# A change to a kernel

A Trainium2 kernel in Tile. Each change is traced through the code before it is run; then its result is given, and at the end why.

## The reference

~~~python
import math
import jax, jax.numpy as jnp
from jax import lax
import numpy as np
D_MODEL = 1024
BATCH = 1
SEQ = 1024
DEPTH = 1
DEC_BATCH = 1
DEC_SEQ = 1024
PAST_LEN = 128
D_MIX = D_MODEL
MLA_HEADS = 4
NOPE_DIM = 128
ROPE_DIM = 64
V_DIM = 128
QK_DIM = NOPE_DIM + ROPE_DIM
Q_LORA = 256
KV_LORA = 128
ROPE_THETA = 10000.0
Q_BLOCK = 128
MLA_WIDTH = MLA_HEADS * V_DIM
FOURIER_WIDTH = D_MIX - MLA_WIDTH
F_GROUPS = 8
F_GROUP_DIM = FOURIER_WIDTH // F_GROUPS
D_IN = Q_LORA + KV_LORA + ROPE_DIM + FOURIER_WIDTH
D_FF = int(math.ceil(8 * D_MODEL / 3 / 256) * 256)
N_MOD = 6
EPS = 1e-6
kernel_name = "hybrid_mla_fnet_adaln_encoder"
def rmsnorm(x, g):
    xf = x.astype(jnp.float32)
    y = xf * lax.rsqrt(jnp.mean(xf * xf, axis=-1, keepdims=True) + EPS)
    return (y * g.astype(jnp.float32)).astype(x.dtype)
def rope_tables(seq):
    pos = jnp.arange(seq, dtype=jnp.float32)
    inv = 1.0 / (ROPE_THETA ** (jnp.arange(0, ROPE_DIM, 2, dtype=jnp.float32) / ROPE_DIM))
    ang = pos[:, None] * inv[None, :]
    return jnp.cos(ang), jnp.sin(ang)
def apply_rope(x, cos, sin):
    half = ROPE_DIM // 2
    xf = x.astype(jnp.float32)
    x1, x2 = xf[..., :half], xf[..., half:]
    out = jnp.concatenate([x1 * cos - x2 * sin, x2 * cos + x1 * sin], axis=-1)
    return out.astype(x.dtype)
def mla_group(q_lat, kv_lat, k_pe, g_q_lat, w_uq, g_kv_lat, w_ukv):
    b, s, _ = q_lat.shape
    cos, sin = rope_tables(s)
    q = (rmsnorm(q_lat, g_q_lat) @ w_uq).reshape(b, s, MLA_HEADS, QK_DIM)
    q_nope, q_pe = q[..., :NOPE_DIM], q[..., NOPE_DIM:]
    q_pe = apply_rope(q_pe, cos[:, None, :], sin[:, None, :])
    kv = (rmsnorm(kv_lat, g_kv_lat) @ w_ukv).reshape(b, s, MLA_HEADS, NOPE_DIM + V_DIM)
    k_nope, v = kv[..., :NOPE_DIM], kv[..., NOPE_DIM:]
    k_pe = apply_rope(k_pe, cos, sin)
    scale = 1.0 / math.sqrt(QK_DIM)
    nb = s // Q_BLOCK
    qn = q_nope.reshape(b, nb, Q_BLOCK, MLA_HEADS, NOPE_DIM).transpose(1, 0, 2, 3, 4)
    qp = q_pe.reshape(b, nb, Q_BLOCK, MLA_HEADS, ROPE_DIM).transpose(1, 0, 2, 3, 4)
    def attend(args):
        qn_b, qp_b = args
        sc = (jnp.einsum('bqhd,bkhd->bhqk', qn_b, k_nope)
              + jnp.einsum('bqhr,bkr->bhqk', qp_b, k_pe)).astype(jnp.float32) * scale
        p = jax.nn.softmax(sc, axis=-1).astype(v.dtype)
        return jnp.einsum('bhqk,bkhd->bqhd', p, v)
    o = lax.map(attend, (qn, qp))
    return o.transpose(1, 0, 2, 3, 4).reshape(b, s, MLA_WIDTH)
def fourier_group(f_in, w_four):
    b, s, _ = f_in.shape
    f = f_in.reshape(b, s, F_GROUPS, F_GROUP_DIM).astype(jnp.float32)
    fr = jnp.real(jnp.fft.fft2(f, axes=(1, 3), norm='ortho')).astype(f_in.dtype)
    out = jnp.einsum('bsgc,gcd->bsgd', fr, w_four)
    return out.reshape(b, s, FOURIER_WIDTH)
def layer(x, c, w_ada, b_ada, g_mix, w_in, g_q_lat, w_uq, g_kv_lat, w_ukv, w_four,
          w_out, g_ffn, w_gate, w_up, w_down):
    mod = jax.nn.silu(c) @ w_ada + b_ada
    sh1, sc1, ga1, sh2, sc2, ga2 = [m[:, None, :] for m in jnp.split(mod, N_MOD, axis=-1)]
    h = rmsnorm(x, g_mix) * (1.0 + sc1) + sh1
    z = h @ w_in
    o1 = Q_LORA
    o2 = o1 + KV_LORA
    o3 = o2 + ROPE_DIM
    q_lat, kv_lat, k_pe, f_in = z[..., :o1], z[..., o1:o2], z[..., o2:o3], z[..., o3:]
    y_mla = mla_group(q_lat, kv_lat, k_pe, g_q_lat, w_uq, g_kv_lat, w_ukv)
    y_four = fourier_group(f_in, w_four)
    mix = jnp.concatenate([y_mla, y_four], axis=-1) @ w_out
    x = x + ga1 * mix
    h2 = rmsnorm(x, g_ffn) * (1.0 + sc2) + sh2
    ffn = (jax.nn.silu(h2 @ w_gate) * (h2 @ w_up)) @ w_down
    return x + ga2 * ffn
def setup_inputs(seed: int = 0) -> dict:
    key = jax.random.key(seed)
    ks = jax.random.split(key, 24)
    f32 = jnp.float32
    def nrm(k, shape, fan_in, mult=1.0):
        return jax.random.normal(k, shape, f32) * (mult * fan_in ** -0.5)
    def gain(k, shape):
        return 1.0 + 0.05 * jax.random.normal(k, shape, f32)
    return {
        "x_prompt": jax.random.normal(ks[0], (BATCH, SEQ, D_MODEL), f32),
        "x_sample": jax.random.normal(ks[1], (DEC_BATCH, DEC_SEQ, D_MODEL), f32),
        "c_prompt": jax.random.normal(ks[2], (BATCH, D_MODEL), f32),
        "c_sample": jax.random.normal(ks[3], (DEC_BATCH, D_MODEL), f32),
        "w_ada": nrm(ks[4], (DEPTH, D_MODEL, N_MOD * D_MODEL), D_MODEL, 0.5),
        "b_ada": 0.02 * jax.random.normal(ks[5], (DEPTH, N_MOD * D_MODEL), f32),
        "g_mix": gain(ks[6], (DEPTH, D_MODEL)),
        "w_in": nrm(ks[7], (DEPTH, D_MODEL, D_IN), D_MODEL),
        "g_q_lat": gain(ks[8], (DEPTH, Q_LORA)),
        "w_uq": nrm(ks[9], (DEPTH, Q_LORA, MLA_HEADS * QK_DIM), Q_LORA),
        "g_kv_lat": gain(ks[10], (DEPTH, KV_LORA)),
        "w_ukv": nrm(ks[11], (DEPTH, KV_LORA, MLA_HEADS * (NOPE_DIM + V_DIM)), KV_LORA),
        "w_four": nrm(ks[12], (DEPTH, F_GROUPS, F_GROUP_DIM, F_GROUP_DIM), F_GROUP_DIM),
        "w_out": nrm(ks[13], (DEPTH, D_MIX, D_MODEL), D_MIX),
        "g_ffn": gain(ks[14], (DEPTH, D_MODEL)),
        "w_gate": nrm(ks[15], (DEPTH, D_MODEL, D_FF), D_MODEL),
        "w_up": nrm(ks[16], (DEPTH, D_MODEL, D_FF), D_MODEL),
        "w_down": nrm(ks[17], (DEPTH, D_FF, D_MODEL), D_FF),
        "g_final": gain(ks[18], (D_MODEL,)),
    }
def reference(x_prompt, x_sample, c_prompt, c_sample, w_ada, b_ada, g_mix, w_in, g_q_lat,
              w_uq, g_kv_lat, w_ukv, w_four, w_out, g_ffn, w_gate, w_up, w_down, g_final):
    def trunk(x, c):
        for l in range(DEPTH):
            x = layer(x, c, w_ada[l], b_ada[l], g_mix[l], w_in[l], g_q_lat[l], w_uq[l],
                      g_kv_lat[l], w_ukv[l], w_four[l], w_out[l], g_ffn[l], w_gate[l],
                      w_up[l], w_down[l])
        return rmsnorm(x, g_final)
    y_prompt = trunk(x_prompt, c_prompt)
    y_sample = trunk(x_sample, c_sample)
    return (y_prompt, y_sample)
_drawn_inputs = setup_inputs
def setup_inputs(seed=0):
    import zlib
    import numpy as np
    out = dict(_drawn_inputs(seed))
    spreads = {}
    factors = {'b_ada': 2.799,
     'g_mix': 6.41,
     'g_q_lat': 8.0,
     'w_uq': 3.144,
     'g_kv_lat': 8.0,
     'g_ffn': 3.898}
    for name, (base, spread) in spreads.items():
        noise = np.random.default_rng([zlib.crc32(name.encode()), seed]).standard_normal(out[name].shape)
        drawn = base * np.exp(spread * noise) if base else spread * noise
        out[name] = __import__('jax').numpy.asarray(drawn.astype(out[name].dtype))
    for name, factor in factors.items():
        out[name] = (out[name] * factor).astype(out[name].dtype)
    return out
~~~

## The kernel

This version passes the check below. Parts that the changes do not touch are left out, as marked.

~~~python
import functools
import math
from contextlib import ExitStack
import numpy as np
import concourse.bass as bass
import concourse.tile as tile
from concourse import mybir
from concourse.masks import make_identity
from concourse._compat import with_exitstack
F32 = mybir.dt.float32
F32R = mybir.dt.float32r
BF16 = mybir.dt.bfloat16
# ... lines 13 to 15 left out
PSUM = bass.MemoryType.PSUM
DRAM = bass.MemoryType.DRAM
P = 128
D = 1024
N = 1024
NC = D // P
# ... lines 22 to 25 left out
QL = 256
KVL = 128
# ... lines 28 to 33 left out
NF = FF // P
EPS = 1e-6
SCALE = 1.0 / math.sqrt(NOPE + ROPE)
NCOS = 256
NNYQ = 24
NZC = NCOS + NNYQ
NZS = 256
NCS = NZC + NZS
NY2 = 2 * NNYQ
ZOW = 4
NTE = 258
NT = 514
@with_exitstack
def hybrid_encoder_kernel(ctx: ExitStack, tc: tile.TileContext, a: dict):
    nc = tc.nc
    here = {}
    def rd(t):
        return t.bitcast(F32)
    def split(hi, lo, src):
        here["a"] = nc.scalar.copy(hi, src).ins
        here["v"] = nc.vector.tensor_tensor(out=lo, in0=src, in1=rd(hi), op=ALU.subtract).ins
# ... lines 55 to 57 left out
    def behind():
        st = ExitStack()
        st.enter_context(tc.issue_after(here["a"]))
        st.enter_context(tc.issue_after(here["v"]))
        return st
    def mm3(out, lh, ll, rh, rl, first, last, cont=False):
        nc.tensor.matmul(out, lh, rh, start=first, stop=False, skip_group_check=cont)
        nc.tensor.matmul(out, lh, rl, start=False, stop=False, skip_group_check=cont)
        nc.tensor.matmul(out, ll, rh, start=False, stop=last, skip_group_check=cont)
    const = ctx.enter_context(tc.tile_pool(name="const", bufs=1))
    tiny = ctx.enter_context(tc.tile_pool(name="tiny", bufs=4))
    dram = ctx.enter_context(tc.tile_pool(name="dram", bufs=1, space=DRAM))
    ident = const.tile([P, P], F32, name="ident")
    make_identity(nc, ident)
    identr = const.tile([P, P], F32R, name="identr")
# ... lines 73 to 79 stand in the diff
        v = tiny.tile([P, 2], F32, name="rs_v")[:, :n]
        y = tiny.tile([P, 2], F32, name="rs_y")[:, :n]
        w = tiny.tile([P, 2], F32, name="rs_w")[:, :n]
        r = tiny.tile([P, 2], F32, name="rs_r")[:, :n]
        if rest is None:
            nc.gpsimd.tensor_scalar(out=v, in0=ms, scalar1=EPS, scalar2=None, op0=ALU.add)
        else:
            nc.gpsimd.tensor_tensor(out=v, in0=ms, in1=rest, op=ALU.add)
        nc.gpsimd.tensor_tensor(out=y, in0=v, in1=mhalf[:, :n], op=ALU.pow)
        nc.gpsimd.tensor_tensor(out=w, in0=y, in1=y, op=ALU.mult)
        nc.gpsimd.tensor_tensor(out=w, in0=w, in1=v, op=ALU.mult)
        nc.gpsimd.tensor_scalar(out=w, in0=w, scalar1=-0.5, scalar2=1.5, op0=ALU.mult, op1=ALU.add)
        here["p"] = nc.gpsimd.tensor_tensor(out=r, in0=w, in1=y, op=ALU.mult).ins
        return r
    s1 = [const.tile([P, NC], F32, name=f"s1_{s}") for s in range(2)]
    sh1 = [const.tile([P, NC], F32, name=f"sh1_{s}") for s in range(2)]
    s2 = [const.tile([P, NC], F32, name=f"s2_{s}") for s in range(2)]
    sh2 = [const.tile([P, NC], F32, name=f"sh2_{s}") for s in range(2)]
# ... lines 98 to 101 left out
    wm_d = [dram.tile([P, 4, D], F32, name=f"wm_d{s}") for s in range(2)]
    wn_d = dram.tile([NY2, D], F32, name="wn_d")
# ... lines 104 to 106 left out
    fo_d = [dram.tile([N, D], F32, name=f"fo_d{s}") for s in range(2)]
# ... lines 108 to 113 left out
    def sub(out, x, y, eng):
        return eng.tensor_tensor(out=out, in0=x, in1=y, op=ALU.subtract).ins
    def add(out, x, y, eng):
        return eng.tensor_tensor(out=out, in0=x, in1=y, op=ALU.add).ins
    def rows(j, u):
        return slice(512 * u + P * j, 512 * u + P * j + P)
    def mod_vecs(mr, bank, bT, gT, bcol, gi, sv, shv):
        pt = bank().rearrange("p (a b) -> p a b", a=4)
        for c in range(4):
            nc.tensor.transpose(pt[:, c, :], mr[:, c * P : (c + 1) * P], ident)
        for s in range(2):
            for j in range(2):
                nc.vector.tensor_tensor(
                    out=shv[s][:, 4 * j : 4 * j + 4], in0=pt[:, :, 32 * j + s],
                    in1=bT[:, bcol + 4 * j : bcol + 4 * j + 4], op=ALU.add)
                nc.vector.tensor_tensor(
                    out=sv[s][:, 4 * j : 4 * j + 4], in0=pt[:, :, 64 + 32 * j + s],
                    in1=bT[:, bcol + 8 + 4 * j : bcol + 12 + 4 * j], op=ALU.add)
            nc.vector.tensor_scalar(out=sv[s], in0=sv[s], scalar1=1.0, scalar2=None, op0=ALU.add)
            nc.vector.tensor_tensor(out=sv[s], in0=sv[s], in1=gT[:, gi, :], op=ALU.mult)
    zpool = ExitStack()
    zp = zpool.enter_context(tc.tile_pool(name="zp", bufs=1, side="right", reuse_waits="tile"))
    zc = [zp.tile([P, 4, NZC], F32, name=f"zc{s}") for s in range(2)]
    zs = [zp.tile([P, 4, NZS], F32, name=f"zs{s}") for s in range(2)]
    zo = [zp.tile([ZOW, NZC], F32, name="zo"), zp.tile([1, NZC], F32, name="zo1")]
    with ExitStack() as st:
# ... lines 140 to 142 left out
        pp = st.enter_context(tc.tile_pool(name="p1_ps", bufs=8, space=PSUM, reuse_waits="tile"))
        def bank():
            return pp.tile([P, 512], F32, tag="b", name="bank")
# ... lines 146 to 163 left out
        bT = w.tile([P, 48], F32, name="bT")
        gT = w.tile([P, 2, NC], F32, name="gT")
# ... lines 166 to 185 left out
        def mod_row(key):
            mr = stile("modrow")
# ... lines 188 to 231 left out
        def extras():
# ... lines 233 to 252 left out
            mr = mod_row(1)
# ... lines 254 to 303 left out
        def x_load(k):
            s, j = pairs[k]
            st1["x", k] = [xtile() for _ in range(2)]
            for u in range(2):
                nc.sync.dma_start(st1["x", k][u], xs[s][rows(j, u), :])
        def norm(k):
            if ("x", k) not in st1:
                x_load(k)
            ms = tiny.tile([P, 2], F32, name="ms")
            xt = st1["x", k]
            for u in range(2):
                t = xt[u]
                jk = w.tile([P, D], BF16, tag="junk", name="junk", bufs=1)
                nc.scalar.activation(jk, t, AF.Square, scale=1.0 / 32.0, accum_out=ms[:, u : u + 1])
            r = rstd(ms, 2)
            for u in range(2):
                nc.vector.tensor_scalar(out=xt[u], in0=xt[u], scalar1=r[:, u : u + 1], scalar2=None, op0=ALU.mult)
# ... lines 321 to 337 left out
        def evenodd(k):
            hf = st1.pop(("hf", k))
            eo = []
            for i, op in enumerate((ALU.add, ALU.subtract)):
# ... lines 342 to 344 left out
                for g in range(2):
                    gs = slice(4 * g, 4 * g + 4)
                    nc.gpsimd.tensor_tensor(out=f[:, gs], in0=hf[:, gs, 0, :], in1=hf[:, gs, 1, :], op=op)
                    split(fh[:, gs], fl[:, gs], f[:, gs])
                eo.append((fh, fl))
            st1["eo", k] = eo
        def zproj(k, u):
            s, j = pairs[k]
            hh, hl_ = st1["hh", k], st1["hl", k]
            ti = 4 * u + j
            pz = bank()
            for c in range(NC):
                mm3(pz[:, :DZ], hh[:, c, u, :], hl_[:, c, u, :], wz_h[:, c, :], wz_l[:, c, :], c == 0, c == NC - 1)
# ... lines 358 to 365 stand in the diff
            t1 = w.tile([P, 2 * ROPE], F32, tag="t1", name="t1", bufs=2)
            nc.vector.tensor_tensor(out=t1[:, :64], in0=kp, in1=ropec[:, ti, :], op=ALU.mult)
            nc.vector.tensor_tensor(out=t1[:, 64:96], in0=kp[:, 32:], in1=ropes[:, ti, :32], op=ALU.mult)
            nc.vector.tensor_tensor(out=t1[:, 96:], in0=kp[:, :32], in1=ropes[:, ti, 32:], op=ALU.mult)
            for d in range(2):
                nc.gpsimd.tensor_tensor(out=sk[:, 384 + 64 * d : 448 + 64 * d], in0=t1[:, :64], in1=t1[:, 64:], op=ALU.add)
            nc.vector.tensor_scalar(out=sk[:, :QL], in0=pz[:, :QL], scalar1=rz[:, 0:1], scalar2=None, op0=ALU.mult)
            nc.vector.tensor_scalar(out=sk[:, QL : QL + KVL], in0=pz[:, QL : QL + KVL], scalar1=rz[:, 1:2],
                                    scalar2=None, op0=ALU.mult)
            kv = w.tile([P, 2, KVL], F32R, tag="kv", name="kv", bufs=2)
            split(kv[:, 0, :], kv[:, 1, :], sk[:, QL : QL + KVL])
            for i in range(2):
                nc.sync.dma_start(ckv_d[s][i][:, ti, :], rd(kv[:, i, :]))
            st1["sk", k, u] = sk
        def latents(k, u):
            s, j = pairs[k]
            ti = 4 * u + j
            sk = st1.pop(("sk", k, u))
            pl = bank()
            for c in range(4):
                nc.tensor.transpose(pl[:, c * P : (c + 1) * P], sk[:, c * P : (c + 1) * P], ident)
            lh = w.tile([P, 512], F32R, tag="lh", name="lh", bufs=2)
            ll = w.tile([P, 512], F32R, tag="ll", name="ll", bufs=2)
            split(lh, ll, pl)
            for i, t in enumerate((lh, ll)):
                nc.sync.dma_start(lat_d[s][i][:, :, ti * P : ti * P + P], rd(t).rearrange("p (a b) -> p a b", a=4))
        def fourier_in(k, i):
            s, j = pairs[k]
            eo = st1["eo", k]
            n0, n1 = ((0, NZC), (NZC, NCS))[i]
            pc = bank()
# ... lines 397 to 403 stand in the diff
            if i == 1 and j == 0 and s == 1:
                po = bank()
                for c in range(NC):
                    mm3(po[:ZOW, :NZC], zoc[0][:, c, :], zoc[1][:, c, :], wcs_h[:, c, :NZC], wcs_l[:, c, :NZC],
                        c == 0, c == NC - 1)
                nc.vector.tensor_copy(zo[0], po[:ZOW, :NZC])
                nc.sync.dma_start(zo[1], zo[0][2:3, :])
# ... lines 411 to 418 left out
        wuvT = w.tile([P, HEADS, KVL], F32, tag="gah1", name="wuvT")
# ... lines 420 to 443 left out
        mod_vecs(mod_row(0), bank, bT, gT, 0, 0, s1, sh1)
        nc.sync.dma_start(c2, a["c2"])
        wf = []
        for q in range(2):
            wf.append(wada_tile())
# ... lines 449 to 451 left out
        wz_split(4, wz1)
        norm(1)
        nc.sync.dma_start(ropec, a["ropec"])
        nc.sync.dma_start(ropes, a["ropes"])
        for i in range(8):
            prep_wcs(i, wf[i // 4])
        zproj(0, 0)
# ... lines 459 to 487 stand in the diff
        p1b.close()
# ... lines 489 to 505 stand in the diff
        bs = slice(256 * b, 256 * b + 256)
        gs = slice(512 * g, 512 * g + 512)
        pc = tiny.tile([P, 1], F32, name="pc")
        place = nc.gpsimd.tensor_tensor(out=pc, in0=S["rr"], in1=S["rr"], op=ALU.add).ins
        with tc.issue_after(place):
            nc.gpsimd.dma_start(fo_d[s][bs, gs], xs[s][bs, gs], accum_op=ALU.add)
    def half(name):
        return e.tile([P, 512], F32, tag="hv", name=name, bufs=2)
    def load_seq(s, lat):
        ckv = [e.tile([P, 8, KVL], F32R, tag=f"ckv{i}", name=f"ckv{i}", bufs=1) for i in range(2)]
        for i in range(2):
            nc.sync.dma_start(rd(lat[i]), lat_d[s][i][:, 2:4, :])
        for i in range(2):
            nc.sync.dma_start(rd(ckv[i]), ckv_d[s][i])
# ... lines 520 to 550 left out
    def rope_flip(s, b, u, pt):
        sk = S.pop(("sk", s, b, u))
        for h in range(HEADS):
            nc.tensor.transpose(pt[:, h, :], sk[:, h, :], identr)
        qp = qp_tile()
        nc.scalar.copy(qp, rd(pt))
        S["qp", s, b, u] = qp
# ... lines 558 to 566 left out
    def stage3_loads():
# ... lines 568 to 575 left out
        for c in range(2):
            wqr = e.tile([P, 768], F32, tag=f"ckv{c}", name="wqr", bufs=1)
            nc.sync.dma_start(wqr, wq_d[:, c])
            split(wq_h[:, c, 512:768], wq_l[:, c, 512:768], wqr[:, 512:768])
            split(wq_h[:, c, 0:512], wq_l[:, c, 0:512], wqr[:, 0:512])
        qa_tiles()
        nc.sync.dma_start(rc, a["ropec"])
        nc.sync.dma_start(rs, a["ropes"])
        load_seq(0, lat)
        return wq_h, wq_l, rc, rs
    with ExitStack() as st:
        early = st.enter_context(ExitStack())
        wa = early.enter_context(tc.tile_pool(name="p2a", bufs=1, reuse_waits="tile"))
        w = st.enter_context(tc.tile_pool(name="p2", bufs=1, side="right", reuse_waits="tile"))
# ... lines 590 to 596 stand in the diff
        nyn = w.tile([P, 2], F32R, name="nyn")
        nyt = w.tile([P, 512], F32R, name="ny")
        for t, sl in ((nyt, slice(0, 512)), (nyn, slice(512, 514))):
            nc.vector.tensor_scalar(out=t, in0=raws[0, 0][:, sl], scalar1=0.0, scalar2=None, op0=ALU.mult)
        def nyq_split():
            for s in range(2):
                ss = slice(NNYQ * s, NNYQ * s + NNYQ)
                split(zn[0][:, :, ss], zn[1][:, :, ss], zc[s][:, :, NCOS:])
            for i in range(2):
                nc.vector.tensor_copy(zno[i], rd(zn[i][:, 0, :]))
# ... lines 607 to 723 stand in the diff
        nc.sync.dma_start(bT, a["bT"])
        gT = wa.tile([P, 2, NC], F32, name="gT2")
        nc.sync.dma_start(gT, a["gT"])
        chunks = {}
        def mod2(c):
            if c + 3 < NC and c >= 0:
                mod2_load(c + 3)
            if c >= 0:
                if c == 0:
                    chunks["ps"] = bank2()
                wt = chunks.pop(c)
                for j in range(4):
                    nc.tensor.matmul(chunks["ps"][32 * j : 32 * j + 32, :], scT[:, c, :], wt[:, j, :],
                                     start=(c == 0), stop=(c == NC - 1))
        def mod2_load(c):
            chunks[c] = wa.tile([P, 4, 512], F32, tag="wada2", name="wada2", bufs=4)
            nc.sync.dma_start(chunks[c], a["w_ada"][c * P : (c + 1) * P, 3 * D : 3 * D + 2048].rearrange("p (j n) -> p j n", n=512))
# ... lines 741 to 762 stand in the diff
                wq_h, wq_l, rc, rs = stage3_loads()
                with tc.issue_after(here["a"]):
                    nc.scalar.activation(tiny.tile([P, 1], F32, tag="pc", name="warm"), cmask[:, 0:1], AF.Exp)
    P2.close()
    zpool.close()
    tail = ExitStack()
    tl = tail.enter_context(tc.tile_pool(name="p4", bufs=1, side="right", reuse_waits="tile"))
    tl_ps = tail.enter_context(tc.tile_pool(name="p4_ps", bufs=1, space=PSUM, side="right", reuse_waits="tile"))
    wv = [tl.tile([P, HEADS, D], F32R, tag=f"wv{i}", name=f"wv{i}") for i in range(2)]
# ... lines 772 to 775 left out
    def out_load(s, b, u):
        r0 = (2 * b + u) * P
        x2 = tl.tile([P, D], F32, tag="x2", name="x2", bufs=2)
        nc.sync.dma_start(x2, fo_d[s][r0 : r0 + P, :])
# ... lines 780 to 783 left out
        gs = slice(512 * g, 512 * g + 512)
# ... lines 785 to 788 left out
    def norm2(s, b, u, pool, later=False):
# ... lines 790 to 794 left out
        sq = nc.scalar.activation(xn, x2, AF.Square, scale=1.0 / 32.0, accum_out=ms[:, 0:1]).ins
        r = rstd(ms[:, 0:1], 1)
        S["xn", s, b, u] = xn
        def scale():
# ... lines 799 to 826 left out
    with ExitStack() as st:
        w = st.enter_context(tc.tile_pool(name="p3", bufs=1, side="right", reuse_waits="tile"))
        pp = st.enter_context(tc.tile_pool(name="p3_ps", bufs=1, space=PSUM, reuse_waits="tile"))
# ... lines 830 to 869 left out
        def values(s, b, h):
# ... lines 871 to 875 left out
            po = gbank()
# ... lines 877 to 884 left out
        def comb_h(s, c):
            A = e.tile([P, 4, 512], F32, tag="lat00", name="hca")
            B = e.tile([P, 4, 512], F32, tag="lat01", name="hcb")
# ... lines 888 to 896 left out
        def wv_load(s, g):
            gs = slice(512 * g, 512 * g + 512)
            raw4 = (w if s == 0 else e).tile([P, 4, 512], F32, tag=f"lat{1 - s}{g}", name="wvr4")
            for h in range(HEADS):
                raw = raw4[:, h, :]
# ... lines 902 to 940 left out
                        nc.scalar.activation(tiny.tile([P, 1], F32, tag="pc", name="warm"), cmask[:, 0:1], AF.Silu)
# ... lines 942 to 967 left out
    with ExitStack() as st:
        w = st.enter_context(tc.tile_pool(name="p5", bufs=1, reuse_waits="tile"))
        HK = (0, 5, 1, 6, 4, 3, 2)
        HSRC = {0: (0, 0), 1: (4, 0), 3: (4, 1), 4: 0, 5: 1, 6: 2, 2: 3}
# ... lines 972 to 974 left out
        def prep_h(H, s, n):
            raw = {}
            def load(i):
                k = HK[i]
                src = h2_d[s][:, HSRC[k][0] : HSRC[k][0] + 4, 512 * HSRC[k][1] : 512 * HSRC[k][1] + 512] \
# ... lines 980 to 1029 left out
        def norm3(u, jk=None):
# ... lines 1031 to 1033 left out
            if jk is None:
                jk = tl.tile([P, D], BF16, tag="ht", name="jk", bufs=2)
# ... lines 1036 to 1038 left out
            def scale():
# ... lines 1040 to 1100 left out
        pp = st.enter_context(tc.tile_pool(name="p5_ps", bufs=8, space=PSUM, reuse_waits="tile"))
        def bank():
            return pp.tile([P, 512], F32, tag="b", name="bank")
# ... lines 1104 to 1116 left out
        for s in range(2):
# ... lines 1118 to 1187 left out
            A = {}
            late = None
            for n, f in enumerate(order):
                cur, nxt = wts, []
                src = combos(n + 1, s == 0 and n == 0) if n + 1 < NF else None
# ... lines 1193 to 1271 left out
                if n % 2 == 1:
                    late = (n // 2, A)
                    A = {}
# ... lines 1275 to 1284 left out
            def prep_last():
                tags = ("H00", "H01", "H50", "H51", "H10", "H11", "H60", "H61", "H40", "H41", "H30")
                raw = {}
# ... lines 1288 to 1314 left out
            def prod2(ps, k, first, last, hook=None):
                for f in range(NF // 2):
                    if f % 2 == 0:
                        raw2 = w.tile([P, 2, 2, 512], F32, tag=f"X{f // 2 % 2}", name="draw", bufs=1)
                    raw = raw2[:, f % 2]
                    nc.sync.dma_start(raw[:, 0, :], s_d[s][k, f])
                    nc.sync.dma_start(raw[:, 1, :], bsrc(k, f))
                    ah, al = hl(raw[:, 0, :])
                    bh, bl = hl(raw[:, 1, :])
# ... lines 1324 to 1336 left out
            def first_squares(half, t, v):
                m[half, t] = tiny.tile([P, 2], F32, name=f"ms_{half}")
                me[half, t] = tiny.tile([P, 1], F32, name=f"me_{half}")
                jk = val()
# ... lines 1341 to 1347 left out
            def rows_out(v0, v1, half, g, ps, s=s, last_part=last_part):
                rr = {}
                def scale(t):
# ... lines 1351 to 1412 left out
            if s == 1:
                ext = quad("H20")
                for t in range(4):
                    tt = slice(t * P, t * P + P)
                    for f, q in enumerate(held):
                        mm3(Z[t], q[:, 0, tt], q[:, 1, tt], q[:, 2, :], q[:, 3, :], False, f == NF // 2 - 1, True)
# ... lines 1419 to 1421 left out
                    nc.vector.tensor_tensor(out=u2[t], in0=u2[t], in1=gf[:, 512:], op=ALU.mult)
                    for g, v in enumerate((c11[t], u2[t])):
                        nc.vector.tensor_scalar(out=v, in0=v, scalar1=r[:, 0:1], scalar2=None, op0=ALU.mult)
                        nc.sync.dma_start(ys[1][P * t : P * t + P, 512 * g : 512 * g + 512], v)
                break
            def first_combos(f):
                if f == NF // 2 - 2:
                    S["w0"] = combos(0)
            prod2(Z, 2, False, True, hooks(steps, first_combos))
            first_w = [hl(v) for v in S.pop("w0")]
            pending = rows_out(c11, u2, 0, 1, Z)
# ... lines 1433 to 1439 stand in the diff
def _constants():
    slots = _slots()
    f4 = np.float32
    inv = f4(1.0) / (f4(10000.0) ** (np.arange(0, ROPE, 2, dtype=f4) / f4(ROPE)))
    ang = (slots.astype(f4)[:, None] * inv[None, :].astype(f4)).astype(f4)
    c, s = np.cos(ang).astype(f4), np.sin(ang).astype(f4)
    ropec = np.concatenate([c, c], 1).reshape(8, P, ROPE).transpose(1, 0, 2)
    ropes = np.concatenate([-s, s], 1).reshape(8, P, ROPE).transpose(1, 0, 2)
    l = np.arange(32)
    cc = np.arange(GD)
    ch = np.cos(2 * np.pi * cc[:, None] * l[None, :] / GD) / 256.0
    ch[:, 0] *= 0.5
    sh = np.sin(2 * np.pi * cc[:, None] * l[None, :] / GD) / 256.0
    sh[:, 0] = np.cos(np.pi * cc) / 256.0
    c2 = np.zeros((P, P))
# ... lines 1455 to 1479 stand in the diff
    slots = _slots()
    sq = {k: np.asarray(v)[0] for k, v in i.items() if k != "g_final"}
    c = np.stack([sq["c_prompt"], sq["c_sample"]])
    w_in, w_uq, w_ukv, w4 = sq["w_in"], sq["w_uq"], sq["w_ukv"], sq["w_four"]
    uq = w_uq.reshape(QL, HEADS, NOPE + ROPE)
    ukv = w_ukv.reshape(KVL, HEADS, NOPE + VD)
    rev = (GD - np.arange(GD)) % GD
    w4t = np.stack([w4, w4[:, rev, :]], 1).transpose(0, 3, 1, 2).reshape(4, P, 2, GD).transpose(1, 0, 2, 3)
    b = sq["b_ada"]
    bga = np.zeros((P, 512), b.dtype)
    for s in range(2):
        for j, o in enumerate((2 * D, 2 * D + 512, 5 * D, 5 * D + 512)):
            bga[32 * j + s] = b[o : o + 512]
    wgu = np.stack([sq["w_gate"], sq["w_up"]]).reshape(2, NC, P, NF, P).transpose(0, 3, 2, 1, 4)
    r = {
        "x0": sq["x_prompt"][slots], "x1": sq["x_sample"][slots],
# ... lines 1496 to 1524 left out
~~~

## The check

Each version is built for the chip and then run in the instruction-level simulator with its race detector on. The run must end, and the outputs must be finite and agree with the reference within bounds. A version can fail by a data race, a semaphore race, a deadlock, NaN or inf, wrong values, a read of memory that it has not written, or a refusal by the build. The simulator fills memory that was never written with NaN and refuses most reads of bytes that still belong to an earlier tile. Tile gives a tile its slot at its first write; tiles of one tag take their slots in the order in which the code first writes them, while other ready work may be reordered; a deadlock over slots is found when the kernel is built.

## Change 1, to the kernel above

~~~diff
--- before.py
+++ after.py
@@ -73,7 +73,7 @@
     nc.vector.tensor_copy(identr, ident)
     mhalf = const.tile([P, 2], F32, name="mhalf")
     nc.gpsimd.memset(mhalf, -0.5)
-    cmask = const.tile([P, 7], F32, name="cmask")
+    cmask = const.tile([P, 8], F32, name="cmask")
     const.tile([P, 8], F32, name="phase")
     nc.sync.dma_start(cmask, a["cmask"])
     def rstd(ms, n, rest=None):
@@ -358,8 +358,8 @@
             jk = w.tile([P, D], BF16, tag="junk", name="junk", bufs=1)
             mz = tiny.tile([P, 2], F32, name="mz")
             nc.scalar.activation(jk[:, :QL], pz[:, :QL], AF.Square, scale=1.0 / 16.0, accum_out=mz[:, 0:1])
-            nc.scalar.activation(jk[:, QL : QL + KVL], pz[:, QL : QL + KVL], AF.Square, scale=1.0 / math.sqrt(KVL),
-                                 accum_out=mz[:, 1:2])
+            here["sq"] = nc.scalar.activation(jk[:, QL : QL + KVL], pz[:, QL : QL + KVL], AF.Square,
+                                              scale=1.0 / math.sqrt(KVL), accum_out=mz[:, 1:2]).ins
             rz = rstd(mz, 2)
             sk = stile("lat")
             kp = pz[:, QL + KVL : DZ]
@@ -397,7 +397,19 @@
             for c in range(NC):
                 mm3(pc[:, : n1 - n0], eo[i][0][:, c, :], eo[i][1][:, c, :], wcs_h[:, c, n0:n1], wcs_l[:, c, n0:n1],
                     c == 0, c == NC - 1)
-            nc.scalar.copy((zc, zs)[i][s][:, j, :], pc[:, : n1 - n0])
+            z, v = (zc, zs)[i][s], pc[:, : n1 - n0]
+            if j % 2 == 0:
+                if (i, j) == (1, 0):
+                    nc.scalar.activation(z[:, j, :], v, AF.Copy, scale=cmask[:, 7:8])
+                else:
+                    nc.scalar.copy(z[:, j, :], v)
+            else:
+                add(z[:, j, :], z[:, j - 1, :], v, nc.vector)
+                if (i, j) == (0, 1):
+                    nc.vector.scalar_tensor_tensor(out=z[:, j - 1, :], in0=z[:, j - 1, :], scalar=cmask[:, 7:8], in1=v,
+                                                   op0=ALU.mult, op1=ALU.subtract)
+                else:
+                    sub(z[:, j - 1, :], z[:, j - 1, :], v, nc.vector)
             if i == 1 and j == 0:
                 for k in range(2):
                     nc.vector.tensor_copy(zoc[k][:, :, 2 * s : 2 * s + 2], rd(eo[1][k][:, :, 0:2]))
@@ -459,29 +471,40 @@
         evenodd(0)
         nk = len(pairs)
         more = extras()
-        def pair(k):
+        def pair(k, also=None):
+            if k + 2 < nk:
+                x_load(k + 2)
+            if also is not None:
+                also(0)
             if k > 0:
                 zproj(k, 0)
+            if also is not None:
+                with tc.issue_after(here["sq"]):
+                    also(1)
             if k + 1 < nk:
                 flip(k + 1, 0)
                 flip(k + 1, 1)
             next(more, None)
             zproj(k, 1)
-            latents(k, 0)
+            if k < nk - 1:
+                latents(k, 0)
             if k + 1 < nk:
                 flip(k + 1, 2)
                 flip(k + 1, 3)
             if k + 2 < nk:
-                x_load(k + 2)
+                norm(k + 2)
             next(more, None)
             fourier_in(k, 0)
-            latents(k, 1)
+            if k > 0:
+                if k == nk - 1:
+                    latents(k, 0)
+                latents(k, 1)
             next(more, None)
             fourier_in(k, 1)
+            if k == 0:
+                latents(k, 1)
             if k + 1 < nk:
                 evenodd(k + 1)
-            if k + 2 < nk:
-                norm(k + 2)
         for k in range(nk - 1):
             pair(k)
         assert next(more, 1) == 1
@@ -489,17 +512,38 @@
         P2 = ExitStack()
         wr = P2.enter_context(tc.tile_pool(name="praw", bufs=1, side="right", reuse_waits="tile"))
         tb = [[None] * 2, [None] * 2]
+        zh = {}
+        def zsplit(s):
+            z = [[wr.tile([P, 4, NCOS], F32R, tag=f"z{k}{i}", name=f"zh{k}{i}", bufs=1) for i in range(2)]
+                 for k in range(2)]
+            od = [wr.tile([P, NCOS], F32R, tag=f"zo{i}", name=f"zod{i}", bufs=1) for i in range(2)]
+            zh[s] = (z, od)
+            def part(k):
+                src = (zc, zs)[k][s]
+                for c in range(0, 4, 2):
+                    split(z[k][0][:, c : c + 2], z[k][1][:, c : c + 2], src[:, c : c + 2, :NCOS])
+                if k == 0:
+                    for i in range(2):
+                        nc.vector.tensor_copy(od[i], rd(z[0][i][:, 0, :]))
+                    split(od[0][0:1, :], od[1][0:1, :], zo[s][0:1, :NCOS])
+            return part
         def raw_tile(name):
-            return wr.tile([P, NT], F32, tag="raw", name=name, bufs=8)
+            return wr.tile([P, NT], F32, tag="raw", name=name, bufs=5)
+        zpart = zsplit(0)
         raws = {}
         for k, n in enumerate((NT, 512)):
-            for c in range(4):
+            for c in range(2):
                 raws[k, c] = raw_tile("raw")
                 nc.sync.dma_start(raws[k, c][:, :n], a["tcos" if k == 0 else "tsin"][:, c, :])
-        tb[0] = [wr.tile([P, 4, NT], F32R, name=f"tb0{i}") for i in range(2)]
-        pair(nk - 1)
-        for c in range(4):
-            split(tb[0][0][:, c, :], tb[0][1][:, c, :], raws[0, c])
+        raws[2, 0] = raw_tile("raw")
+        nc.sync.dma_start(raws[2, 0][:, :NTE], a["tmid"])
+        tb[0] = [wr.tile([P, 2, NT], F32R, name=f"tb0{i}") for i in range(2)]
+        tm = wr.tile([P, NTE], F32R, name="tm")
+        pair(nk - 1, zpart)
+        with tc.issue_after(here["sq"]):
+            for c in range(2):
+                split(tb[0][0][:, c, :], tb[0][1][:, c, :], raws[0, c])
+            nc.scalar.copy(tm, raws[2, 0][:, :NTE])
     S = {}
     def add_x(i):
         s, b, g = i // 8, i // 2 % 4, i % 2
@@ -590,7 +634,7 @@
         pp = st.enter_context(tc.tile_pool(name="p2_ps", bufs=8, space=PSUM, reuse_waits="tile"))
         def bank2():
             return pp.tile([P, 512], F32, tag="b", name="bank")
-        zh, wms = {}, {}
+        wms = {}
         zn = [wa.tile([P, 4, NY2], F32R, name=f"zn{i}") for i in range(2)]
         zno = [wa.tile([P, NY2], F32R, name=f"zno{i}") for i in range(2)]
         An = [w.tile([P, 2, 2], F32R, name=f"An{i}") for i in range(2)]
@@ -607,117 +651,123 @@
             for s in range(2):
                 ss = slice(NNYQ * s, NNYQ * s + NNYQ)
                 split(zno[0][0:1, ss], zno[1][0:1, ss], zo[s][0:1, NCOS:])
-        def zsplit(s):
-            z = [[wa.tile([P, 4, NCOS], F32R, tag=f"z{k}{i}", name=f"zh{k}{i}", bufs=1) for i in range(2)]
-                 for k in range(2)]
-            od = [wa.tile([P, NCOS], F32R, tag=f"zo{i}", name=f"zod{i}", bufs=1) for i in range(2)]
-            for k, src in enumerate((zc[s], zs[s])):
-                for c in range(0, 4, 2):
-                    split(z[k][0][:, c : c + 2], z[k][1][:, c : c + 2], src[:, c : c + 2, :NCOS])
-            for i in range(2):
-                nc.vector.tensor_copy(od[i], rd(z[0][i][:, 0, :]))
-            split(od[0][0:1, :], od[1][0:1, :], zo[s][0:1, :NCOS])
-            zh[s] = (z, od)
         def dft(s):
             z, od = zh.pop(s)
             A = [w.tile([P, 2, 512], F32R, tag=f"A{i}", name=f"A{i}", bufs=1) for i in range(2)]
             B = [w.tile([P, 2, 512], F32R, tag=f"B{i}", name=f"B{i}", bufs=1) for i in range(2)]
-            for q in (0, 2, 1) if s == 0 else (0, 1):
-                m = NY2 if q == 2 else P
+            pe, po = {}, {}
+            def parts(q):
+                if q == 2:
+                    return zn, zno
                 sl = slice(P * q, P * q + P)
-                pe, po = bank2(), bank2()
-                for c in range(4):
-                    zz = [(zn[i] if q == 2 else z[0][i][:, :, sl])[:, c, :] for i in range(2)]
-                    mm3(pe[:m, :NTE], zz[0], zz[1], tb[0][0][:, c, :NTE], tb[0][1][:, c, :NTE], c == 0, c == 3)
-                for c in range(4):
-                    if q == 2:
-                        zz = [zno[i] if c == 0 else zn[i][:, c, :] for i in range(2)]
-                    else:
-                        zz = [od[i][:, sl] if c == 0 else z[0][i][:, c, sl] for i in range(2)]
-                    mm3(po[:m, :256], zz[0], zz[1], tb[0][0][:, c, NTE:NT], tb[0][1][:, c, NTE:NT], c == 0, c == 3)
-                if q == 2:
-                    ah = w.tile([NY2, 576], F32R, name="nyh")
-                    al = w.tile([NY2, 576], F32, name="nyl")
-                    parts = [(ah[:, o : o + n], al[:, o : o + n]) for o, n in ((0, 256), (256, 256), (512, 2))]
-                else:
-                    parts = [(A[0][:, q, o : o + 256], A[1][:, q, o : o + 256]) for o in (0, 256)]
-                    parts.append((An[0][:, q, :], An[1][:, q, :]))
-                for (vh, vl), v in zip(parts, (pe[:m, :256], po[:m, :256], pe[:m, 256:NTE])):
-                    split(vh, vl, v)
-                if q == 2:
-                    nc.vector.tensor_scalar(out=al[:, :NT], in0=al[:, :NT], scalar1=cmask[:m, 1:2], scalar2=None, op0=ALU.mult)
-                    for t, o in ((nyt, slice(0, 512)), (nyn, slice(512, 514))):
-                        nc.vector.scalar_tensor_tensor(out=t[:m], in0=rd(ah[:, o]), scalar=cmask[:m, 0:1], in1=al[:, o],
-                                                       op0=ALU.mult, op1=ALU.add)
-            for q in range(2):
+                return [z[0][i][:, :, sl] for i in range(2)], [od[i][:, sl] for i in range(2)]
+            def even(q):
+                zq, m = parts(q)[0], NY2 if q == 2 else P
+                pe[q] = bank2()
+                for c in range(2):
+                    mm3(pe[q][:m, :NTE], zq[0][:, 2 * c + 1, :], zq[1][:, 2 * c + 1, :],
+                        tb[0][0][:, c, :NTE], tb[0][1][:, c, :NTE], c == 0, False)
+                for i in range(2):
+                    nc.tensor.matmul(pe[q][:m, :NTE], zq[i][:, 0, :], tm, start=False, stop=(i == 1))
+            def odd(q):
+                (zq, oq), m = parts(q), NY2 if q == 2 else P
+                po[q] = bank2()
+                for c in (1, 0):
+                    zz = oq if c == 0 else [zq[i][:, 2, :] for i in range(2)]
+                    mm3(po[q][:m, :256], zz[0], zz[1], tb[0][0][:, c, NTE:NT], tb[0][1][:, c, NTE:NT], c == 1, c == 0)
+            def cos_out(q):
+                for o, v in ((0, pe[q]), (256, po[q])):
+                    split(A[0][:, q, o : o + 256], A[1][:, q, o : o + 256], v[:, :256])
+                split(An[0][:, q, :], An[1][:, q, :], pe[q][:, 256:NTE])
+            def nyq_out():
+                m = NY2
+                ah = w.tile([P, 512], F32R, tag="ed0", name="nyh", bufs=3)
+                al = w.tile([P, 512], F32, tag="ed1", name="nyl", bufs=3)
+                bh = tiny.tile([P, 2], F32R, tag="pc", name="nybh")
+                bl = tiny.tile([P, 2], F32, tag="pc", name="nybl")
+                for t, h, l, v in ((nyt[:m, :256], ah[:m, :256], al[:m, :256], pe[2][:m, :256]),
+                                   (nyt[:m, 256:], ah[:m, 256:], al[:m, 256:], po[2][:m, :256]),
+                                   (nyn[:m], bh[:m], bl[:m], pe[2][:m, 256:NTE])):
+                    nc.scalar.copy(h, v)
+                    nc.scalar.activation(l, v, AF.Copy, scale=cmask[:m, 1:2])
+                    nc.vector.scalar_tensor_tensor(out=t, in0=rd(h), scalar=cmask[:m, 0:1], in1=l, op0=ALU.mult, op1=ALU.add)
+            def sines(q):
                 sl = slice(P * q, P * q + P)
                 pb = bank2()
-                for c in range(4):
-                    mm3(pb, z[1][0][:, c, sl], z[1][1][:, c, sl], tb[1][0][:, c, :], tb[1][1][:, c, :], c == 0, c == 3)
+                for k in range(2):
+                    ks = slice(256 * k, 256 * k + 256)
+                    for c in range(2):
+                        mm3(pb[:, ks], z[1][0][:, 2 * c + k, sl], z[1][1][:, 2 * c + k, sl],
+                            tb[1][0][:, c, ks], tb[1][1][:, c, ks], c == 0, c == 1)
                 split(B[0][:, q, :], B[1][:, q, :], pb)
+            even(0)
+            even(1)
+            for q in range(2):
+                odd(q)
+                cos_out(q)
+            if s == 0:
+                even(2)
+                odd(2)
+                nyq_out()
+            for q in range(2):
+                sines(q)
             return A, B, nyt
-        def prep_wm(s):
-            wm = [w.tile([P, 4, D], F32R, tag=f"wm{i}", name=f"wm{i}", bufs=1) for i in range(2)]
-            wn = w.tile([P, D], F32R, tag="wn", name="wn", bufs=1)
+        def prep_wm(s, g):
+            gs = slice(512 * g, 512 * g + 512)
+            wm = [w.tile([P, 4, 512], F32R, tag=f"wm{g}{i}", name=f"wm{g}{i}", bufs=1) for i in range(2)]
             for c in range(4):
-                for g in range(2):
-                    gs = slice(512 * g, 512 * g + 512)
-                    raw = raw_tile("wraw")[:, :512]
-                    nc.sync.dma_start(raw, wm_d[s][:, c, gs])
-                    if c < 2:
-                        split(wm[0][:, c, gs], wm[1][:, c, gs], raw)
-                    else:
-                        nc.scalar.activation(wm[0][:, c, gs], raw, AF.Copy, scale=cmask[:, 6:7])
-                        nc.vector.scalar_tensor_tensor(out=wm[1][:, c, gs], in0=raw, scalar=cmask[:, 6:7],
-                                                       in1=rd(wm[0][:, c, gs]), op0=ALU.mult, op1=ALU.subtract)
-            for g in range(2):
-                gs = slice(512 * g, 512 * g + 512)
-                wnr = w.tile([P, 512], F32, tag="wnr", name="wnr", bufs=1)
-                wnh = w.tile([P, 512], F32R, tag="wnh", name="wnh", bufs=1)
-                nc.gpsimd.memset(wnr, 0.0)
-                nc.sync.dma_start(wnr[:NY2], wn_d[:, gs])
-                nc.scalar.copy(wnh, wnr)
-                nc.vector.tensor_tensor(out=wnr, in0=wnr, in1=rd(wnh), op=ALU.subtract)
-                nc.vector.tensor_scalar(out=wnr, in0=wnr, scalar1=cmask[:, 3 + 2 * s : 4 + 2 * s], scalar2=None, op0=ALU.mult)
-                nc.vector.scalar_tensor_tensor(out=wn[:, gs], in0=rd(wnh), scalar=cmask[:, 2 + 2 * s : 3 + 2 * s], in1=wnr,
-                                               op0=ALU.mult, op1=ALU.add)
-            wms[s] = (wm, wn)
-        def fourier_out(s, ABn, j):
+                raw = raw_tile("wraw")[:, :512]
+                nc.sync.dma_start(raw, wm_d[s][:, c, gs])
+                if c < 2:
+                    split(wm[0][:, c, :], wm[1][:, c, :], raw)
+                else:
+                    nc.scalar.activation(wm[0][:, c, :], raw, AF.Copy, scale=cmask[:, 6:7])
+                    nc.vector.scalar_tensor_tensor(out=wm[1][:, c, :], in0=raw, scalar=cmask[:, 6:7],
+                                                   in1=rd(wm[0][:, c, :]), op0=ALU.mult, op1=ALU.subtract)
+            wn = w.tile([P, 512], F32R, tag=f"wn{g}", name="wn", bufs=1)
+            wnr = w.tile([P, 512], F32, tag="wnr", name="wnr", bufs=1)
+            wnh = w.tile([P, 512], F32R, tag="wnh", name="wnh", bufs=1)
+            nc.gpsimd.memset(wnr, 0.0)
+            nc.sync.dma_start(wnr[:NY2], wn_d[:, gs])
+            nc.scalar.copy(wnh, wnr)
+            nc.scalar.activation(wnr, wnr, AF.Copy, scale=cmask[:, 3 + 2 * s : 4 + 2 * s])
+            nc.vector.scalar_tensor_tensor(out=wn, in0=rd(wnh), scalar=cmask[:, 2 + 2 * s : 3 + 2 * s], in1=wnr,
+                                           op0=ALU.mult, op1=ALU.add)
+            wms[s, g] = (wm, wn)
+        def fourier_out(s, ABn, j, g):
             A, B, ny = ABn
-            wm, wn = wms[s]
+            wm, wn = wms[s, g]
             js = slice(P * j, P * j + P)
-            for g in range(2):
-                gs = slice(512 * g, 512 * g + 512)
-                pa, pb = bank2(), bank2()
+            gs = slice(512 * g, 512 * g + 512)
+            pa, pb = bank2(), bank2()
+            for q in range(2):
+                mm3(pa, A[0][:, q, js], A[1][:, q, js], wm[0][:, q, :], wm[1][:, q, :], q == 0, False)
+            nc.tensor.matmul(pa, ny[:, js], wn, start=False, stop=True)
+            for q in range(2):
+                mm3(pb, B[0][:, q, js], B[1][:, q, js], wm[0][:, 2 + q, :], wm[1][:, 2 + q, :], q == 0, q == 1)
+            ea = w.tile([P, 512], F32, tag="ea", name="ea", bufs=3)
+            nc.scalar.copy(ea, pa)
+            ed = [w.tile([P, 512], F32, tag=f"ed{u}", name="ed", bufs=3) for u in range(2)]
+            sub(ed[0], ea, pb, nc.vector)
+            add(ed[1], ea, pb, nc.vector)
+            if j == 0:
+                pn = bank2()
                 for q in range(2):
-                    mm3(pa, A[0][:, q, js], A[1][:, q, js], wm[0][:, q, gs], wm[1][:, q, gs], q == 0, False)
-                nc.tensor.matmul(pa, ny[:, js], wn[:, gs], start=False, stop=True)
-                for q in range(2):
-                    mm3(pb, B[0][:, q, js], B[1][:, q, js], wm[0][:, 2 + q, gs], wm[1][:, 2 + q, gs], q == 0, q == 1)
-                ea = w.tile([P, 512], F32, tag="ea", name="ea", bufs=3)
-                nc.scalar.copy(ea, pa)
-                ed = [w.tile([P, 512], F32, tag=f"ed{u}", name="ed", bufs=3) for u in range(2)]
-                sub(ed[0], ea, pb, nc.vector)
-                add(ed[1], ea, pb, nc.vector)
-                if (s, j, g) == (1, 0, 0):
-                    for u in range(2):
-                        rope_flip(0, 0, u, pp.tile([P, 512], F32R, tag="b", name="pqt").rearrange("p (a b) -> p a b", a=4))
-                if j == 0:
-                    pn = bank2()
-                    for q in range(2):
-                        mm3(pn[:2, :], An[0][:, q, :], An[1][:, q, :], wm[0][:, q, gs], wm[1][:, q, gs], q == 0, False)
-                    nc.tensor.matmul(pn[:2, :], nyn, wn[:, gs], start=False, stop=True)
-                    nc.scalar.copy(ed[1][0:1, :], pn[0:1, :])
-                for u in range(2):
-                    (nc.sync if s == 0 else nc.gpsimd).dma_start(fo_d[s][rows(j, u), gs], ed[u])
-        zsplit(0)
+                    mm3(pn[:2, :], An[0][:, q, :], An[1][:, q, :], wm[0][:, q, :], wm[1][:, q, :], q == 0, False)
+                nc.tensor.matmul(pn[:2, :], nyn, wn, start=False, stop=True)
+                nc.scalar.copy(ed[1][0:1, :], pn[0:1, :])
+            for u in range(2):
+                (nc.sync if s == 0 else nc.gpsimd).dma_start(fo_d[s][rows(j, u), gs], ed[u])
+        tb[1] = [wa.tile([P, 2, 512], F32R, name=f"tb1{i}") for i in range(2)]
+        for c in range(2):
+            split(tb[1][0][:, c, :], tb[1][1][:, c, :], raws[1, c][:, :512])
         nyq_split()
-        tb[1] = [wa.tile([P, 4, 512], F32R, name=f"tb1{i}") for i in range(2)]
-        for c in range(4):
-            split(tb[1][0][:, c, :], tb[1][1][:, c, :], raws[1, c][:, :512])
         abn = dft(0)
-        prep_wm(0)
-        zsplit(1)
+        prep_wm(0, 0)
+        prep_wm(0, 1)
+        zpart = zsplit(1)
+        zpart(0)
+        zpart(1)
         scT = wa.tile([P, NC, 32], F32, name="scT2")
         nc.sync.dma_start(scT, sc_d)
         bT = wa.tile([P, 48], F32, name="bT2")
@@ -741,22 +791,28 @@
         for c in range(3):
             mod2_load(c)
         for s in range(2):
-            for j in (1, 2, 3, 0):
-                if s == 1 and j == 0:
+            for n in range(8):
+                g, j = n // 4, (1, 2, 3, 0)[n % 4]
+                if s == 1 and n == 6:
                     for u in range(2):
                         rope_q(0, 0, u, bank2)
                     absorb_q(0, 0, 0, bank2)
-                fourier_out(s, abn, j)
+                if s == 1 and n == 7:
+                    for u in range(2):
+                        rope_flip(0, 0, u, pp.tile([P, 512], F32R, tag="b", name="pqt").rearrange("p (a b) -> p a b", a=4))
+                fourier_out(s, abn, j, g)
                 if s == 0:
-                    n = (1, 2, 3, 0).index(j)
-                    mod2(2 * n)
-                    mod2(2 * n + 1)
+                    mod2(n)
+                    if n == 3:
+                        prep_wm(1, 0)
             if s == 0:
                 mr = wa.tile([P, 512], F32, name="modrow2")
                 nc.vector.tensor_copy(mr, chunks.pop("ps"))
                 abn = dft(1)
-                prep_wm(1)
-                mod_vecs(mr, bank2, bT, gT, 24, 1, s2, sh2)
+                last = here["v"]
+                prep_wm(1, 1)
+                with tc.issue_after(last):
+                    mod_vecs(mr, bank2, bT, gT, 24, 1, s2, sh2)
                 early.close()
                 E3 = ExitStack()
                 e = E3.enter_context(tc.tile_pool(name="p3e", bufs=1, side="left", reuse_waits="tile"))
@@ -1433,7 +1489,9 @@
             X = Y = Z = None
             H = Hn
 def _slots():
-    t = np.concatenate([np.arange(0, 512, 2), np.arange(1, 512, 2)])
+    e, o = np.arange(0, 256, 2), np.arange(1, 256, 2)
+    t = np.concatenate([e, 512 - e, o, 512 - o])
+    t[P] = 256
     m = (N - t) % N
     m[0] = 512
     return np.concatenate([t, m])
@@ -1455,25 +1513,31 @@
     for b in range(2):
         c2[64 * b : 64 * b + 64, 32 * b : 32 * b + 32] = ch
         c2[64 * b : 64 * b + 64, 64 + 32 * b : 64 + 32 * b + 32] = sh
-    t = slots[:512].astype(np.int64)
-    ke = np.concatenate([np.arange(0, 512, 2), [512]])
-    ko = np.arange(1, 512, 2)
-    tcos = np.zeros((512, NT))
+    t = np.concatenate([slots[:P], slots[2 * P : 3 * P]]).astype(np.int64)
+    ke = np.concatenate([slots[: 2 * P], [512]]).astype(np.int64)
+    ko = slots[2 * P : 4 * P].astype(np.int64)
+    tcos = np.zeros((256, NT))
     tcos[:, :257] = np.cos(2 * np.pi * ((t[:, None] * ke[None, :]) % N) / N)
     tcos[:, NTE:] = np.cos(2 * np.pi * ((t[:, None] * ko[None, :]) % N) / N)
     tsin = np.sin(2 * np.pi * ((t[:, None] * np.concatenate([ke[:256], ko])[None, :]) % N) / N)
-    cmask = np.zeros((P, 7))
+    tsin[0, 256:] = 1 - (ko - 1) % 4
+    tmid = np.zeros((P, NTE))
+    tmid[0, :257] = ke % 4
+    cmask = np.zeros((P, 8))
     cmask[0:16, 0] = 1
     cmask[16:24, 1] = 1
     cmask[0:8, 2] = 1
     cmask[16:24, 2] = 1
     cmask[8:16, 3] = 1
+    for k in (0, 2):
+        cmask[:, k] -= cmask[:, k + 1]
     cmask[24:48, 0:2] = cmask[0:24, 0:2]
     cmask[24:48, 4:6] = cmask[0:24, 2:4]
     cmask[:, 6] = np.arange(P) % 32 != 0
+    cmask[1:, 7] = 1
     r = {
         "ropec": ropec, "ropes": ropes, "c2": c2, "cmask": cmask,
-        "tcos": tcos.reshape(4, P, NT).transpose(1, 0, 2), "tsin": tsin.reshape(4, P, 512).transpose(1, 0, 2),
+        "tcos": tcos.reshape(2, P, NT).transpose(1, 0, 2), "tsin": tsin.reshape(2, P, 512).transpose(1, 0, 2), "tmid": tmid,
     }
     return {k: np.ascontiguousarray(v.astype(f4)) for k, v in r.items()}
 def _layout(i):
~~~

### Trace

1. The hunks in order.
 - `cmask` grows from 7 to 8 columns.
 - `zproj` records `here["sq"]`.
 - `fourier_in` folds row block j into j-1 inside `zc`/`zs`.
 - `pair` gets an `also` hook, and moves `x_load`, `norm` and `latents`.
 - `zsplit` moves to pool `praw` (tags `z00`..`z11`, `zo0`, `zo1`). Tag `raw` goes from 8 to 5 bufs, `tb0` is halved, and `tm` is new.
 - `dft` is rewritten over half tables; `nyq_out` uses tags `ed0`, `ed1`, `pc`.
 - `prep_wm` and `fourier_out` are split by g, with tags `wm{g}{i}` and `wn{g}`.
 - The s loop runs n = 0..7.
 - The host side changes `_slots`, `tcos`, `tsin`, `tmid` and `cmask`.

2. `_slots`. e = 0,2..254, 512-e = 512,510..258, o = 1..255, 512-o = 511..257. `t[P] = 256` replaces the 512 at index 128. So t covers 0..511 once. m = 1024-t gives 513..1023 plus m[0]=512, and m[128]=768. All 1024 rows appear once. `rows(j, u)` still addresses 128-row blocks, and the rope tables are built from the same `_slots()`.

3. Does the fold match the cosines? cos(2π(512-t)k/1024) = (-1)^k cos(2πtk/1024), so even k needs the sum and odd k the difference. `add(z[:, j, :], z[:, j - 1, :], v, nc.vector)` puts the sum in blocks 1 and 3; the difference goes to 0 and 2. The add reads block j-1 before the difference overwrites it, which Tile orders as a WAR. `even` takes `2 * c + 1`, thus blocks 1 and 3, with `tcos` rows from `slots[:P]` and `slots[2P:3P]`, t = e and o. `odd` takes block 2 with c=1 and `oq` with c=0. These agree.

4. Partition 0 of blocks 0/1 pairs t=0 with t=256, which are not mirrors. For i=0, j=1, row 0: block 1 = f0+f256, and block 0 = 0·f0-f256 because `cmask[1:, 7] = 1` leaves row 0 zero. For even k the truth is f0+(-1)^(k/2) f256. `even` adds `zq[i][:, 0, :]` times `tm`, whose row 0 is ke%4, 0 or 2: f0+f256-2f256 at k=2, and f0+f256 at k=0. At k=512, 512%4=0, right. Odd k: f256 has cosine 0, and `od` row 0 is replaced by `zo[s][0:1, :NCOS]`, the h0-h512 projection, with cosine 1. `z[0]` itself keeps -f256, since `od` is a copy. Correct.

5. Sines: sin(πk-x) = -(-1)^k sin x, so even k uses blocks 0,2 and odd k blocks 1,3; `z[1][0][:, 2 * c + k, sl]` does that, with columns 0:256 holding ke and 256:512 ko. Row 0: at (i,j)=(1,0) the copy is scaled by `cmask[:, 7:8]`, so row 0 is 0; then block 1 row 0 is v, the 256 term. `tsin[0, 256:] = 1 - (ko - 1) % 4` gives 1 for k=1 and -1 for k=3, matching sin(πk/2). For even k both are multiplied by sin 0 = 0 on finite data. Closed.

6. Legality of the fold: each vector instruction has one PSUM input, `v`, and one SBUF input. The Trainium skill's PSUM page allows VectorE at most one tensor input from PSUM and says pointer scalars do not count; `cmask[:, 7:8]` is in SBUF anyway. The outputs are fp32 in SBUF.

7. PSUM groups. In `sines` two groups share bank `pb`, columns 0:256 then 256:512. The second `start` clears the has_written bits of the bank, not the data; the PSUM page says only an open group is harmed, and group k=0 has reached stop at c=1. In `even`, starting is only at c=0's first matmul, and `stop=(i == 1)` ends it. `odd` starts at c=1 and stops at c=0, in loop order (1, 0). Sound.

8. Nyquist masks. Formerly hi·c0 + (v-hi)·c1. Now `l` = v·c1, and t = hi·(c0-c1)+l, the same quantity, as `cmask[:, k] -= cmask[:, k + 1]` runs for k=0 and 2. The copies to rows 24:48 and columns 4:6 follow that subtraction, so s=1's columns 4, 5 are also adjusted. `prep_wm` matches: `wnr` is scaled unsubtracted. Rows 48..127 of `wnr` come from the memset, and those of `nyt` from `raws[0, 0]` times 0, whose 514 columns are still loaded.

9. Slots in `nyq_out`: `ah`, `al` take `ed0`/`ed1`, 3 bufs, and free after the vector op; `bh`, `bl` take two of four `pc` slots. The third triple reads `pe[2][:m, 256:NTE]`, two columns, into `nyn[:m]`. All have readers right after their writers. No circular wait.

10. Moved `zsplit(0)`. Are `zc[0]`, `zs[0]`, `zo[0]` complete when `also(0)` is traced at the top of `pair(nk - 1)`? The list `pairs` is left out; `zo` is computed when s is 1 and j is 0. With s outer or j outer, all of s=0 lies before the last pair, (1,3). `here["sq"]` exists because `k > 0` runs `zproj(k, 0)` first. `zsplit(1)` reuses tags `z..` with bufs=1, traced after `dft(0)`, the last reader of the s=0 tiles; PE completes those without needing anything from `zpart(1)`.

11. `pair` order. k=0: latents(0,0) early, latents(0,1) after `fourier_in(0,1)`. Middle k=3: (3,0) early, (3,1) after `fourier_in(3,0)`. k=7: both after `fourier_in(7,0)`. Each once, each after its `zproj`. At most two `sk` tiles live; that was already so when `zproj(k,1)` preceded `latents(k,0)`. Could an extra's `stile` block on the deferred (0,1)? One `sk` was already live at other `next(more, None)` calls, and no second one is live here. `x_load(k + 2)` now precedes the flips of k+1; it reuses x slots of pair k, whose flips were traced in pair k-1. The buffer count of `xtile` is left out. `norm(k + 2)` uses `x` tiles loaded earlier in the same call.

12. `prep_wm(1, 0)` comes at s=0, n=3, after `fourier_out(0, abn, 0, 0)`, the last reader of `wms[0, 0]`; `prep_wm(1, 1)` comes after n=7. j order 1,2,3,0 in each g covers all eight. `mod2(n)` for n=0..7 calls each c once. `mod_vecs` behind `last`, the vector op of `sines(1)`, adds a forward edge only. `rope_q` at n=6 precedes `rope_flip` at n=7.

13. The five `raw` tiles: two cos, two sin, one mid; the later `wraw` tiles wait for their readers, all traced before `prep_wm(0, 0)`.

14. Space: `praw` before is 8·2080+2·8224 = 33088. After: 16384+2048+10400+8256+1056 = 38144, so +5056. Pool `p2a` loses 18432 and 8192; pool `p2` loses nyh and nyl, 4608. While `p3e` is open the net is about +448 bytes. In stage 1's tail it is +5056 beside pools left out, so no total can be formed; this is the residual risk. How `tmid` reaches `a` is also left out.

15. Weighing: the arithmetic folds check including row 0, every new tile has a writer before its reader, and slots turn over without a cycle. The riskiest access is the `tm` correction reading block 0's row 0, closed by `tmid[0, :257] = ke % 4` and the masked difference in `fourier_in`. Space is the open possibility, below a pass in likelihood. The forecast is that the version passes.

Verdict before the run: it passes the check (chance of passing: 82 in 100).

### Result

The version passed the check. It also gave the right result on a Trainium2 chip.

## Why change 1 passed

A near version gave wrong values:

~~~text
output 0 (1, 1024, 1024): relative error 5.785e-01 (under 2e-2 is asked for); farthest at (0, 554, 808): -4.1693243980407715 for 5.49949836730957
output 1 (1, 1024, 1024): relative error 5.649e-01 (under 2e-2 is asked for); farthest at (0, 766, 153): 5.074307918548584 for -2.7499804496765137
~~~

From that version to this one (the hunks that bear on the fault; 6 others are left out):

~~~diff
--- before.py
+++ after.py
@@ -1510,6 +1515,6 @@
         c2[64 * b : 64 * b + 64, 64 + 32 * b : 64 + 32 * b + 32] = sh
     t = np.concatenate([slots[:P], slots[2 * P : 3 * P]]).astype(np.int64)
-    ke = np.concatenate([np.arange(0, 512, 2), [512]])
-    ko = np.arange(1, 512, 2)
+    ke = np.concatenate([slots[: 2 * P], [512]]).astype(np.int64)
+    ko = slots[2 * P : 4 * P].astype(np.int64)
     tcos = np.zeros((256, NT))
     tcos[:, :257] = np.cos(2 * np.pi * ((t[:, None] * ke[None, :]) % N) / N)
~~~

The sequence transform makes output rows k and 1024 - k from the table column of frequency k, and `fourier_out` stores column block `js` with `fo_d[s][rows(j, u), gs]`. Those rows are in `_slots()` order: `add_x` adds `xs[s]` to the same rows, and `xs` was gathered by `slots`. The new `_slots` runs e, 512 - e, o, 512 - o, so the frequency columns had to follow. The decisive lines are `ke = np.concatenate([slots[: 2 * P], [512]])` and `ko = slots[2 * P : 4 * P]`; the rule comes from the code.

The near version kept `np.arange(0, 512, 2)` and `np.arange(1, 512, 2)`, which had equalled the slot order only before the change. Under the new order, column blocks 0 and 2 still match, while 1 and 3 hold mirrored frequencies except at 256 and 384. That is 254 of 512 columns, and through k and 1024 - k 508 rows per sequence. Everything stays finite, as the message's 5.785e-01 and 5.649e-01 show for both outputs. Its farthest rows fit: 554 is 1024 - 470 and 766 is 1024 - 258, both in a mirrored block. `tmid` and `tsin[0, 256:]` derive from `ke` and `ko`, so they follow either order. The 6 other hunks of that difference are not printed, so what they change cannot be read here; the printed lines alone put wrong frequencies in these rows.

The trace in hindsight. The forecast was right. Steps 3 to 5 decided it: the fold over input rows, row 0 included, recounts correctly. The output side was not checked. Step 2 noted that `rows(j, u)` addresses slot blocks and step 5 that columns hold `ke` then `ko`, but neither compared the two orders, where the near version broke.

Step 8 is false in "so s=1's columns 4, 5 are also adjusted": `cmask[24:48, 4:6] = cmask[0:24, 2:4]` copies a subtracted column 2 but an unsubtracted column 3, so only column 4 is adjusted. The result settles step 14's stage 1 space and its doubt about `tmid` reaching `a`. Step 10's order of `pairs` and step 11's `xtile` count rested on left-out lines.

To carry over. When a change reorders the slots of a transform whose output rows share the input's slot order, check the table's frequency columns against that order as well as its input rows.
